# A change to a kernel

A Trainium2 kernel in raw Bass. Each change is traced through the code before it is run; then its result is given, and at the end why.

## The inputs

From the reference program:

~~~python
D_MODEL = 1024
BATCH = 1
SEQ = 512
DEPTH = 1
HEAD_DIM = 64
ATTN_SCALE = HEAD_DIM ** -0.5
SWA_Q_HEADS = 8
SWA_KV_HEADS = 2
SWA_GROUP = SWA_Q_HEADS // SWA_KV_HEADS
SWA_WINDOW = 128
SWA_BLOCK = 128
MOBA_HEADS = 8
MOBA_BLOCK = 256
MOBA_TOPK = 3
MOBA_Q_CHUNK = 32
NUM_BUCKETS = 32
MAX_EXACT = NUM_BUCKETS // 2
MAX_DISTANCE = 2048
N_ATTN_HEADS = SWA_Q_HEADS + MOBA_HEADS
SWA_Q_W = SWA_Q_HEADS * HEAD_DIM
SWA_KV_W = SWA_KV_HEADS * HEAD_DIM
MOBA_W = MOBA_HEADS * HEAD_DIM
N_BRANCHES = 2
IN_WIDTHS = (SWA_Q_W, SWA_KV_W, SWA_KV_W, MOBA_W, MOBA_W, MOBA_W, D_MODEL, D_MODEL)
IN_TOTAL = SWA_Q_W + 2 * SWA_KV_W + 3 * MOBA_W + N_BRANCHES * D_MODEL
D_FF = 4 * D_MODEL
N_MOD = 6
RMS_EPS = 1e-6
DEPTH_2 = 2
N_EVEN = (DEPTH_2 + 1) // 2
N_ODD = DEPTH_2 // 2
MIX_W = D_MODEL
A_WIDTH = MIX_W // 2
A_GROUPS = 8
A_GDIM = A_WIDTH // A_GROUPS
CHUNK = 128
B_WIDTH = MIX_W // 2
B_HEADS = 8
B_HDIM = B_WIDTH // B_HEADS
QBLOCK = 128
C_HEADS = 4
C_V = MIX_W // C_HEADS
def setup_inputs(seed=0):
    out = dict(first_inputs(seed))
    for name, value in second_inputs(seed + 1).items():
        if name != "x":
            out[name + "_2"] = value
    return out
def setup_inputs(seed=0):
    import zlib
    import numpy as np
    out = dict(_drawn_inputs(seed))
    spreads = {}
    factors = {'norm1_g': 7.591,
     'norm2_g': 2.879,
     'attn_sinks': 64.0,
     'sg_ln_g_2': 4.029,
     'sg_ln_b_2': 8.0,
     'sb_q_norm_g_2': 6.675,
     'sb_k_norm_g_2': 6.704,
     'od_conv_b_2': 8.0,
     'od_i_b_2': 64.0,
     'od_out_norm_g_2': 3.662}
    for name, (base, spread) in spreads.items():
        noise = np.random.default_rng([zlib.crc32(name.encode()), seed]).standard_normal(out[name].shape)
        drawn = base * np.exp(spread * noise) if base else spread * noise
        out[name] = jnp.asarray(drawn.astype(out[name].dtype))
    for name, factor in factors.items():
        out[name] = (out[name] * factor).astype(out[name].dtype)
    return out
~~~

## The kernel

This version passes the check below. Parts that the changes do not touch are left out, as marked.

~~~python
from contextlib import ExitStack
import numpy as np
import concourse.bass as bass
from concourse import mybir
P = 128
S = 512
KT = 8
F32 = mybir.dt.float32
F32R = mybir.dt.float32r
ALU = mybir.AluOpType
ACT = mybir.ActivationFunctionType
AX = mybir.AxisListType.X
NEG = -1.0e30
# ... lines 14 to 20 stand in the diff
                  ("mlp0", 8), ("mlp1", 8), ("sinks", 8), ("qn", 1), ("kn", 1), ("convw", 32), ("convb", 8),
                  ("ong", 8), ("ib", 1), ("fb", 1)):
    COLS[_name] = (_at, _at + _n)
# ... lines 24 to 31 stand in the diff
    plan += [("vb", c) for c in range(4)]
    for n, f in enumerate([("qb", n) for n in range(4)] + [("kb", n) for n in range(4)]
                          + [("ga", n) for n in range(8)]):
        plan += [f, ("ada", 16 + 2 * n), ("ada", 17 + 2 * n)]
    plan += [("gb", n) for n in range(8)]
    plan += [("br", n) for n in range(8)] + [("wo", n) for n in range(8)]
    def mlp(tag):
        out = []
        for b in range(4):
# ... lines 41 to 48 stand in the diff
    plan += [("og8", 0)] + [("oqk", n) for n in (0, 4, 1, 5, 2, 6, 3, 7)] + [("ov", c) for c in range(8)]
    plan += [("oo", n) for n in range(8)]
    plan += [("owo", n) for n in range(8)]
    plan += mlp("m2")
    return plan
def build(nc, W, X, CV, PAR, CON, OH, LNG, LNB, SGB, SGW, RB, OUT):
    scr = nc.dram_tensor("bias_scratch", (16, 640), F32)
    plan = chunk_plan()
# ... lines 57 to 59 left out
    with ExitStack() as ctx:
        def sb(name, shape, dt=F32):
            return ctx.enter_context(nc.sbuf_tensor(name, shape, dt))
        def put(eng, fn, waits, sem, by=1):
            for t in waits:
                if t is not None and waited.get((eng, t[0]), 0) < t[1]:
                    waited[(eng, t[0])] = t[1]
                    queue[eng].append(("w", t))
            if sem is None:
                queue[eng].append(("i", fn, None, 0))
                return None
            if sem not in sems:
                sems[sem] = ctx.enter_context(nc.semaphore(sem))
            count[sem] = count.get(sem, 0) + by
            queue[eng].append(("i", fn, sem, by))
            return (sem, count[sem])
        def pe(fn, waits=(), sem=None):
            return put("tensor", fn, waits, sem)
        def act(fn, waits=(), sem="act"):
            return put("scalar", fn, waits, sem)
        def dve(fn, waits=(), sem="dve"):
            return put("vector", fn, waits, sem)
        def pool(fn, waits=(), sem="pool"):
            return put("gpsimd", fn, waits, sem)
        def dma(fn, sem, waits=(), eng="sync"):
            return put(eng, fn, waits, sem, 16)
# ... lines 86 to 91 left out
        con = sb("con", [P, NCON])
        mod = sb("mod", [P, 48])
        gs = sb("gs", [P, 24])
        TMP = sb("TMP", [P, 4, S])
# ... lines 96 to 98 left out
        ARENA = sb("ARENA", [P, ARENA_N])
        PSB = [ctx.enter_context(nc.psum_tensor(f"ps{i}", [P, S], F32)) for i in range(8)]
        bank_free = [()] * 8
        def ps(b, lo=0, hi=S):
            return PSB[b][:, lo:hi]
        def pc(name, j=0):
            return par[:, COLS[name][0] + j:COLS[name][0] + j + 1]
        def cc(name):
            return con[:, CC[name][0]:CC[name][1]]
# ... lines 108 to 110 left out
            def take(self, *shape):
                n = 1
                for d in shape:
                    n *= d
                v = ARENA[:, self.at:self.at + n]
                self.at += n
                assert self.at <= ARENA_N, self.at
                if len(shape) == 2:
                    v = v.rearrange("p (a b) -> p a b", b=shape[1])
                if len(shape) == 3:
                    v = v.rearrange("p (a b c) -> p a b c", b=shape[1], c=shape[2])
                return v
        def r32(ap):
            return ap.bitcast(F32)
# ... lines 125 to 143 left out
        def split_next():
            n = state["split"]
            if n >= len(split_ids):
                return
            i = split_ids[n]
            if i >= state["dma"]:
                return
            state["split"] += 1
            r, s = i % NRAW, n % NHL
            th = act(lambda e: e.activation(WH[:, s, :], RAW[:, r, :], ACT.Copy), [raw_tok[i], hl_free[s]], "w_hi")
            tl = dve(lambda e: e.tensor_tensor(WL[:, s, :], RAW[:, r, :], r32(WH[:, s, :]), ALU.subtract),
                     [th], "w_lo")
            hl_tok[i] = tl
            release(i, tl)
        def take(key):
            i = state["next"]
            assert plan[i] == key, (plan[i], key)
            state["next"] += 1
            while key[0] != "ada" and state["split"] <= split_no[i]:
                assert split_ids[state["split"]] < state["dma"]
                split_next()
            return i
# ... lines 166 to 171 left out
        WIDE, NARROW = (0, 1, 4, 5), (0, 1)
# ... lines 173 to 177 left out
        def gemm(*jobs, mid=None, end_=None):
# ... lines 179 to 184 left out
            for k in range(KT):
                if k == 5 and mid is not None:
                    mid()
                for i, s, b, rhs, _ in run:
                    hi, lo, tok = rhs(k)
# ... lines 190 to 204 left out
        def vgemm(tag, c0, rhs, banks, evac):
            def part(c):
# ... lines 207 to 213 left out
                for tt in range(4):
                    b = banks[tt]
                    for kk in range(2):
                        k = 2 * c + kk
                        hi, lo, tok = rhs(k)
# ... lines 219 to 248 left out
        ones1 = cc("ones")[:, 0:1]
        ident = cc("ident")
        sq_state = {"t": None, "free": None}
        def square_in(k, tok):
# ... lines 253 to 260 left out
        def token_sums(tiles, b, c0):
            for tt in range(4):
                for n, (ap, tok) in enumerate(tiles):
                    t = pe(lambda e, tt=tt, ap=ap, n=n: e.matmul(PSB[b][:, c0 + tt:c0 + tt + 1],
                                                                 ap[:, 128 * tt:128 * tt + 128], ones1,
                                                                 start=(n == 0), stop=(n == len(tiles) - 1)),
                           [tok, t_con, *bank_free[b]], "ss" if tt == 3 and n == len(tiles) - 1 else None)
            return t
# ... lines 269 to 276 left out
        RS = {"at": 0}
# ... lines 278 to 290 left out
        def fold(k, tok, g, dst, waits):
            hi, lo = dst[0][:, k, :], dst[1][:, k, :]
            t2 = act(lambda e: e.activation(hi, XT[:, k, :], ACT.Identity, scale=g(k)), [tok, *waits], "n_hi")
# ... lines 294 to 296 left out
        def folded(out, g, dst, waits, then):
            def f(k, tok):
                out[k] = fold(k, tok, g, dst, waits())
                then(k, tok)
# ... lines 301 to 318 left out
            def f(b, t):
                hi, lo = dst[0][:, k, :], dst[1][:, k, :]
                t2 = act(lambda e: e.activation(hi, ps(b), ACT.Copy), [t, after], "o_hi")
                t3 = dve(lambda e: e.tensor_tensor(lo, ps(b), r32(hi), ALU.subtract), [t2], "o_lo")
                return t2, t3
            return f
        def add_x(k, gcol, xtok, then=None):
            def f(b, t):
                if gcol is None:
                    r = dve(lambda e: e.tensor_tensor(XT[:, k, :], ps(b), XT[:, k, :], ALU.add), [t, xtok[k]], "x")
                else:
                    r = dve(lambda e: e.scalar_tensor_tensor(XT[:, k, :], ps(b), gcol(k), XT[:, k, :],
                                                             ALU.mult, ALU.add), [t, xtok[k]], "x")
                xtok[k] = r
                if then is not None:
                    then(k, r)
                return (r,)
            return f
        mlp_in = {"t": None}
        def mlp(tag, rhs, dst, gcol, xtok, t_read, then, scaled):
            for blk in range(4):
                hid = [None] * KT
                jobs = []
                for n in range(8):
                    def ev(b, t, n=n):
# ... lines 344 to 359 left out
                if blk == 0:
                    gemm(*jobs[0:2], mid=sums if scaled else None, end_=bring if scaled else None)
                for job in jobs[2 if blk == 0 else 0:]:
                    gemm(job)
                mlp_in["t"] = ("mm", count["mm"])
                for n in range(8):
                    gemm(((tag + "o", 8 * blk + n), lambda k: hid[k],
                          add_x(n, gcol, xtok, then if blk == 3 else None)))
                t_read = ("mm", count["mm"])
            return t_read
        t_csb = dma(lambda e: e.dma_start(CSB[:], bass.AP(CV.tensor, CV.offset, [[0, P], [1, 1024]])), "d_c",
                    eng="scalar")
        load_ahead()
# ... lines 373 to 387 stand in the diff
        xs, xn = (ARENA[:, o:o + 4096].rearrange("p (a b) -> p a b", b=S) for o in (2560, 9216))
        sq = [act(lambda e, k=k: e.activation(xs[:, k, :], XT[:, k, :], ACT.Square), [t_x0[k // 2]], "sq") for k in range(KT)]
        n1 = COLS["norm1"][0]
        t_m, h1t = [None] * KT, [None] * KT
        def scale_shift(k):
            ada(8 + k)
            t = ada(k)
            t_m[k] = dve(lambda e: e.scalar_tensor_tensor(gs[:, 8 + k:9 + k], mod[:, 8 + k:9 + k], 1.0,
                                                          par[:, n1 + k:n1 + k + 1], ALU.add, ALU.mult), [t], "g1")
        t = sq[0]
        for k in range(1, KT):
            t = dve(lambda e, k=k: e.tensor_tensor(xs[:, 0, :], xs[:, 0, :], xs[:, k, :], ALU.add), [t, sq[k]], "ssq")
            if k == 3:
                scale_shift(0)
        t = t_xs_end = token_sums([(xs[:, 0, :], t)], 6, 0)
        scale_shift(1)
        nrs = NS[:, 7, 0:4]
        t = dve(lambda e: e.tensor_scalar(nrs, PSB[6][:, 0:4], 1.0 / 1024, EPS, ALU.mult, ALU.add), [t], "rs")
        bank_free[6] = (t,)
        t = act(lambda e: e.activation(nrs, nrs, ACT.Sqrt), [t], "sqrt")
        t = dve(lambda e: e.reciprocal(nrs, nrs), [t], "rs")
        t = spread(nrs, t, 7)
        t_r = act(lambda e: e.activation(SQ[:], ps(7), ACT.Copy), [t], "rb")
# ... lines 411 to 417 stand in the diff
            if 1 <= k < KT - 1:
                scale_shift(k + 1)
            tn = pool(lambda e, k=k: e.tensor_tensor(xn[:, k, :], XT[:, k, :], SQ[:], ALU.mult), [t_r, t_x0[k // 2]], "xn")
            j = tmp()
            hi, lo = A[0][:, k, :], A[1][:, k, :]
            t1 = act(lambda e, k=k, j=j: e.activation(TMP[:, j, :], xn[:, k, :], ACT.Identity, scale=gs[:, 8 + k:9 + k],
                                                      bias=mod[:, k:k + 1]), [tn, t_m[k], *tmp_free[j]], "nrm")
            t2 = act(lambda e, j=j, hi=hi: e.activation(hi, TMP[:, j, :], ACT.Copy), [t1], "n_hi")
            los.append((k, j, hi, lo, t2))
# ... lines 427 to 437 stand in the diff
            t_v = dve(lambda e, lo=lo, hi=hi, n=n: e.tensor_tensor(vbias[0:16, lo:hi], PSB[2 + n][0:16, 0:hi - lo],
                                                                   ohm[0:16, lo:hi], ALU.add), [t, t_oh], "vb_sb")
            bank_free[2 + n] = (t_v,)
        t_scr = dma(lambda e: e.dma_start(scr.ap(), vbias[0:16, :]), "d_scr", [t_v], eng="gpsimd")
        ar = Arena()
        QA = ar.take(4, S)
        KA = ar.take(1, S)
        QB = ar.take(4, S)
        KB = ar.take(4, S)
        VA = ar.take(4, 128)
        VB = ar.take(4, S)
        TR = ar.take(2, S)
# ... lines 450 to 459 left out
            def f(b, t):
                r = act(lambda e: e.activation(dst, ps(b), ACT.Copy), [t, t_arena, t_xs_end], "ev")
                tq[(name, n)] = r
                return (r,)
# ... lines 464 to 475 left out
            t_vb[tt] = act(lambda e: e.activation(VB[:, tt, :], ps(b), ACT.Copy), [t, t_arena], "ev")
# ... lines 477 to 479 left out
        for tt in range(4):
# ... lines 481 to 483 left out
        t_va = act(lambda e: e.activation(VA.rearrange("p a b -> p (a b)"), ps(6), ACT.Copy), [t, t_arena], "ev")
        bank_free[6] = (t_va,)
        fill = []
        def filler(n=1):
            for _ in range(n):
                if fill:
                    fill.pop(0)()
# ... lines 491 to 494 left out
        hs = {}
# ... lines 496 to 509 left out
        def swa_a(h, q, z):
            c, r0 = h % 4, 64 * (h // 4)
            t_T = load_bias(h, q, 256)
            for i in range(4):
                b = 2 + i // 2
                k0 = max(0, 128 * (i - 1))
# ... lines 516 to 582 left out
        OFF = [0, 512, 896, 1152]
        WID = [512, 384, 256, 128]
# ... lines 585 to 641 left out
        def f_gemm(key, rhs, ev):
            return lambda: gemm((key, rhs, ev))
        def f_ada(j):
            def f():
                ada(j)
                t_ada.append(ada(j + 1))
                split_ahead()
# ... lines 649 to 651 left out
            def f(b, t):
                out[n] = act(lambda e: e.activation(dst, ps(b), ACT.Sigmoid), [t, *after], "sg")
                return (out[n],)
            return f
        def keep_ga(n):
            def f(b, t):
                t_ga[n] = act(lambda e: e.activation(XT[:, n, :], ps(b), ACT.Copy), [t, t_xread], "ev")
                return (t_ga[n],)
# ... lines 660 to 699 left out
        ar = Arena()
# ... lines 701 to 705 left out
        mrg = [None] * KT
        xtok = [None] * KT
        for n in range(8):
# ... lines 709 to 711 left out
            for half in range(2):
                b = gbank()
                bb.append(b)
                for k in range(4 * half, 4 * half + 4):
                    hi, lo, tok = att[k]
# ... lines 717 to 728 left out
            t1 = dve(lambda e, n=n, j=j, b=bb[0]: e.tensor_tensor(TMP[:, j, :], ps(b), XT[:, n, :], ALU.mult),
                     [t_a, t_ga[n], *tmp_free[j]], "mrg")
            bank_free[bb[0]] = (t1,)
            xtok[n] = dma(lambda e, n=n: e.dma_start(XT[:, n, :], X[:, S * n:S * n + S]), f"d_x{n}", [t1], eng="gpsimd")
            t2 = dve(lambda e, n=n, j2=j2, b=bb[1]: e.tensor_tensor(TMP[:, j2, :], ps(b), GB[:, n, :], ALU.mult),
                     [t, t_gb[n], *tmp_free[j2]], "mrg")
            bank_free[bb[1]] = (t2,)
            t3 = dve(lambda e, j=j, j2=j2: e.tensor_tensor(TMP[:, j, :], TMP[:, j, :], TMP[:, j2, :], ALU.add),
                     [t2], "mrg")
            tmp_free[j2] = (t3,)
            hi, lo = A[0][:, n, :], A[1][:, n, :]
            t4 = act(lambda e, j=j, hi=hi: e.activation(hi, TMP[:, j, :], ACT.Copy), [t3, t_h1_end], "n_hi")
            t5 = dve(lambda e, j=j, hi=hi, lo=lo: e.tensor_tensor(lo, TMP[:, j, :], r32(hi), ALU.subtract),
                     [t4], "n_lo")
# ... lines 743 to 750 stand in the diff
        n2 = COLS["norm2"][0]
        t_g2 = dve(lambda e: e.scalar_tensor_tensor(gs[:, 16:24], mod[:, 32:40], 1.0, par[:, n2:n2 + 8],
                                                    ALU.add, ALU.mult), [t_mod], "g1")
        sums()
        h2 = norm_x(spread(RS["n"], RS["tn"], 7), lambda k: gs[:, 16 + k:17 + k], lambda k: mod[:, 24 + k:25 + k], B, t_g2, t_br_end)
# ... lines 756 to 759 left out
        def square_both(k, tok):
            square_in(k, tok)
# ... lines 762 to 774 left out
        def sums_both():
# ... lines 776 to 779 left out
            ta = dve(lambda e: e.tensor_scalar(na, PSB[6][:, 0:4], 1.0 / 1024, EPS, ALU.mult, ALU.add), [t], "rs")
# ... lines 781 to 793 left out
        def h3(k):
            return h3t[k]
        ar = Arena()
        QE = ar.take(4, S)
        KE = ar.take(4, S)
        VE = ar.take(4, S)
        MX = ar.take(4, S)
        VG = ar.take(4, S)
        LG, LB = CSB[:, 0:512], CSB[:, 512:1024]
        SW = ar.take(8, 128)
        SBT = ar.take(4, 128)
# ... lines 805 to 813 stand in the diff
        tq = {}
        def keep2(name, n, dst):
            def f(b, t):
                tq[(name, n)] = dve(lambda e: e.tensor_tensor(dst, ps(b), SQ[:], ALU.mult), [t, RS["t"], *t_old], "rr")
                j = tmp()
                hsq[(name, n)] = (j, act(lambda e: e.activation(TMP[:, j, :], dst, ACT.Square),
                                         [tq[(name, n)], *tmp_free[j]], "sq"))
                return (tq[(name, n)],)
            return f
        hsq = {}
        def head_sums(m):
            j, tq_ = hsq[todo[m][0:2]]
            halves = cc("bd")[:, 0:128:64]
# ... lines 827 to 833 stand in the diff
            for m in (2 * c, 2 * c + 1):
                t = head_sums(m)
            h = HN[:, 16 * c:16 * c + 16]
            for m in (2 * c, 2 * c + 1):
                mul, add = todo[m][4:6]
                t = dve(lambda e, m=m, mul=mul, add=add: e.tensor_scalar(HN[:, 8 * m:8 * m + 8], PSB[2][:, 8 * m:8 * m + 8],
                                                                         mul, add, ALU.mult, ALU.add), [t, *t_old], "hn")
            bank_free[2] = (t,)
            t = act(lambda e: e.activation(h, h, ACT.Sqrt), [t], "sqrt")
            return dve(lambda e: e.reciprocal(h, h), [t], "hn")
        def head_apply(c, t):
            for m, b in ((2 * c, 3), (2 * c + 1, 7)):
                name, n, dst, g, *_ = todo[m]
                for tt in range(4):
                    for r0 in (0, 64):
                        v = HN[:, 8 * m + 2 * tt + r0 // 64:8 * m + 2 * tt + r0 // 64 + 1]
                        lhs = bass.AP(v.tensor, v.offset, [v.ap[0], [0, 64]])
                        ts = pe(lambda e, tt=tt, r0=r0, lhs=lhs, b=b: e.matmul(
                            PSB[b][r0:r0 + 64, 128 * tt:128 * tt + 128], lhs, ident, start=True, stop=True),
                            [t, t_con, *bank_free[b]], "spr" if tt == 3 and r0 else None)
                tq[(name, n)] = dve(lambda e, dst=dst, g=g, b=b: e.scalar_tensor_tensor(dst, dst, g, ps(b), ALU.mult, ALU.mult),
                                    [ts], "qkn")
                bank_free[b] = (tq[(name, n)],)
        def scale_x(k):
            xtok[k] = dve(lambda e: e.scalar_tensor_tensor(XT[:, k, :], XT[:, k, :], pc("final", k), ps(6),
                                                           ALU.mult, ALU.mult), [two["r1"]], "x")
        t_vg = [None] * 4
        def ev_vg(tt, b, t):
# ... lines 862 to 868 left out
        def layer_norm():
            for tt in range(4):
# ... lines 871 to 873 left out
                t = dve(lambda e, tt=tt, v=v: e.tensor_scalar(v, v, st[:, tt, 6:7], st[:, tt, 10:11],
                                                              ALU.subtract, ALU.mult), [t], "ln")
                t = dve(lambda e, v=v: e.tensor_tensor(v, v, LG, ALU.mult), [t, t_ev], "ln")
                t_vg[tt] = dve(lambda e, v=v: e.tensor_tensor(v, v, LB, ALU.add), [t], "ln")
        todo = []
        for n in range(4):
            todo += [("eq", n, QE[:, n, :], pc("qn"), 1.0, 64 * EPS), ("ek", n, KE[:, n, :], pc("kn"), 1.0 / 64, EPS)]
        jobs = [((name, n), h3, keep2(name, n, dst)) for name, n, dst, *_ in todo]
        gemm(*jobs[0:2], mid=sums_both, end_=bring_both)
        dma(lambda e: e.dma_start(LG, LNG), "d_ev", [*t_old, two["sq2"]], eng="gpsimd")
        dma(lambda e: e.dma_start(LB, LNB), "d_ev", eng="gpsimd")
# ... lines 885 to 917 stand in the diff
                           [t, RS["tn"], *t_old], "ev")
            return (t_ve[tt],)
        t_mx = [None] * 4
        def spatial():
            for gp in range(4):
                b = gbank()
                for tt in range(4):
                    for g in (2 * gp, 2 * gp + 1):
                        r0 = 64 * (g % 2)
                        last = tt == 3 and g % 2 == 1
                        t = pe(lambda e, b=b, tt=tt, g=g, r0=r0: e.matmul(
                            PSB[b][r0:r0 + 64, 128 * tt:128 * tt + 128], VG[:, tt, 64 * g:64 * g + 64], SW[:, g, :],
# ... lines 930 to 936 left out
        def ev_u(n):
            def f(b, t):
                j = tmp()
                t0 = dve(lambda e: e.tensor_tensor(TMP[:, j, :], ps(b), SQ[:], ALU.mult), [t, RS["t"], *tmp_free[j]], "rr")
                t1 = act(lambda e: e.activation(TMP[:, j, :], TMP[:, j, :], ACT.Gelu_apprx_tanh), [t0], "gelu")
                t2 = dve(lambda e: e.tensor_tensor(TMP[:, j, :], TMP[:, j, :], MX[:, n, :], ALU.mult),
                         [t1, t_mx[n]], "um")
                hi, lo = A[0][:, n, :], A[1][:, n, :]
                t3 = act(lambda e: e.activation(hi, TMP[:, j, :], ACT.Copy), [t2, t_mlp_end], "n_hi")
                t4 = dve(lambda e: e.tensor_tensor(lo, TMP[:, j, :], r32(hi), ALU.subtract), [t3], "n_lo")
                tmp_free[j] = (t4,)
                y[n] = (hi, lo, t4)
                return (t0,)
# ... lines 950 to 975 stand in the diff
                b = st_bank()
                for m, (i, q0, q1, c0) in enumerate(part):
                    t = pe(lambda e, b=b, i=i, q0=q0, q1=q1, c0=c0: e.matmul(
# ... lines 979 to 994 stand in the diff
                      (384, 512, ON, 384)],
                     [(0, 256, U, 1024), (0, 256, ON, 256), (128, 256, ON, 896)]]
            for part, (lo, hi) in zip(parts, PIECES):
                b = st_bank()
                for m, (c0, c1, lhs, l0) in enumerate(part):
                    t = pe(lambda e, b=b, c0=c0, c1=c1, lhs=lhs, l0=l0, m=m, n=len(part): e.matmul(
                        ps(b, c0, c1), lhs, L[:, l0:l0 + c1 - c0], start=(m == 0), stop=(m == n - 1)),
                        [hs[("z", h)], t_con, *(bank_free[b] if m == 0 else ())],
# ... lines 1003 to 1012 stand in the diff
            jobs = [(i, 128 * i, 128 * i + 128, 128 * i) for i in range(4)]
            jobs += [(i, 128 * (i + 1), 512, LATE[i][0]) for i in (0, 1, 2)]
            for m, (i, q0, q1, z0) in enumerate(jobs):
                t = pe(lambda e, m=m, i=i, q0=q0, q1=q1, z0=z0: e.matmul(
                    PSB[b][r0:r0 + 64, q0:q1], VE[:, i, 64 * h:64 * h + 64], ZR[z][:, z0:z0 + q1 - q0],
                    start=(m == 0), stop=(m == 6)),
                    [hs[("z", h)], *t_ve, *(bank_free[b] if m == 0 else ())], "pv" if m == 6 else None)
# ... lines 1020 to 1035 stand in the diff
        t_h3_end = ("mm", count["mm"])
        t_old = [("pv", count["pv"]), ("qk", count["qk"]), ("um", count["um"])]
        h4t, h5t, h6t = [None] * KT, [None] * KT, [None] * KT
        ewo = [(("ewo", n), lambda k: y[k],
                add_x(n, None, xtok, folded(h4t, par_g("mlp0"), B, lambda: (t_par, t_h3_end), square_in))) for n in range(8)]
        gemm(*ewo[0:2])
        for n in range(2, 8):
            gemm(ewo[n])
        t_mlp_end = mlp("m1", lambda k: h4t[k], A, None, xtok, ("mm", count["mm"]),
                        folded(h5t, par_g("mix1"), B, lambda: (mlp_in["t"],), square_in), True)
        def h5(k):
            return h5t[k]
        ar = Arena()
# ... lines 1049 to 1054 left out
        T2 = ar.take(S)
# ... lines 1056 to 1060 left out
        ar.at = at0
        WR = ar.take(2, 1280)
# ... lines 1063 to 1092 left out
            def f(b, t):
                q = n // 4
                j = tmp()
                tc = dve(lambda e: e.tensor_tensor(CT[:, q, 3:515], ps(b), SQ[:], ALU.mult),
                         [t, t_pad, RS["t"], *ct_free[q], *t_old], "rr")
                t = act(lambda e: e.activation(TMP[:, j, :], CT[:, q, 3:515], ACT.Identity, scale=pc("convw", 4 * n + 3),
                                               bias=pc("convb", n)), [tc, *tmp_free[j]], "cv0")
                conv_at[n] = (j, t)
                return (tc,)
# ... lines 1102 to 1118 left out
        def ev_vo(half):
            def f(tt, b, t):
                r = act(lambda e, n=RS["n"]: e.activation(VO[:, tt, 512 * half:512 * half + 512], ps(b), ACT.Identity,
                                                          scale=n[:, tt:tt + 1]), [t, RS["tn"], *t_old], "ev")
                t_vo[half][tt] = r
                return (r,)
# ... lines 1125 to 1127 left out
        cs_free = [()] * 2
# ... lines 1129 to 1131 left out
            def f(b, t):
                o = OG[:, n % 4, :]
                t = dve(lambda e: e.tensor_tensor(o, ps(b), SQ[:], ALU.mult), [t, RS["t"], *og_free[n % 4], *t_old], "rr")
                t_og[n] = act(lambda e: e.activation(o, o, ACT.Sigmoid), [t], "sg")
                return (t,)
            gemm((("oo", n), h5, f))
        def ml_a(h, q):
            W = WR[:, q, :]
# ... lines 1140 to 1142 left out
            t_dm = dve(lambda e: e.tensor_tensor(dm, nv, bcast(cc("cmask"), 4), ALU.add),
                       [t_nm[h], t_con, *tmp_free[j]], "dm")
# ... lines 1145 to 1152 left out
            for i in range(4):
# ... lines 1154 to 1159 left out
                if i != 2:
                    lo, hi = ((0, 512), (512, 896), (896, 1280))[min(i, 2)]
                    c0 = 64 if i == 3 else 0
                    ts = dve(lambda e, b=b, lo=lo, hi=hi, c0=c0: e.scalar_tensor_tensor(
# ... lines 1164 to 1166 left out
        def ml_b(h, q):
            ts = hs[("w", h)]
            W = WR[:, q, :]
            sq_t = []
            for e_, b in ((0, 5), (1, 7)):
                for i in range(4):
                    l = VO[:, i, 256 * h + 128 * e_:256 * h + 128 * e_ + 128]
                    t = pe(lambda e, b=b, i=i, l=l: e.matmul(
                        ps(b, 128 * i, 512), l, W[:, OFF[i]:OFF[i] + WID[i]], start=(i == 0), stop=(i == 3)),
                        [ts, *t_vo[0], *(t_vo[1] if h >= 2 else ()), *(bank_free[b] if i == 0 else ())],
                        "nd" if i == 3 else None)
                j = tmp()
                tc = act(lambda e, e_=e_, b=b: e.activation(HT[:, e_, :], ps(b), ACT.Copy), [t, *ht_free["t"]], "num")
# ... lines 1180 to 1206 stand in the diff
            t = dve(lambda e: e.reciprocal(c[:, 16:20], c[:, 16:20]), [t], "hd")
# ... lines 1208 to 1213 stand in the diff
            cs_free[q] = (tf,)
            for e_ in range(2):
                k = 2 * h + e_
                j = tmp()
# ... lines 1218 to 1224 left out
                t3 = act(lambda e, j=j, hi=hi: e.activation(hi, TMP[:, j, :], ACT.Copy), [t2, t_mlp_end], "n_hi")
# ... lines 1226 to 1241 left out
        for i in range(4):
            for c0, src in ((0, LI), (16, FX)):
                t = pe(lambda e, i=i, b=b, c0=c0, src=src: e.transpose(
                    PSB[b][:, c0 + 4 * i:c0 + 4 * i + 4], src[0:4, 128 * i:128 * i + 128], con[0:4, 0:4]),
                    [hs["rows"], t_con, *bank_free[b]], "tr" if i == 3 and c0 else None)
        t_ac = dve(lambda e, b=b: e.tensor_copy(acol, PSB[b][:, 0:16]), [t], "ac")
        t_em = act(lambda e, b=b: e.activation(emc, PSB[b][:, 16:32], ACT.Exp), [t, t_ac], "em")
        bank_free[b] = (t_ac, t_em)
        for h in range(4):
            b = gbank()
            t = pe(lambda e, b=b, h=h: e.matmul(ps(b), con[0:4, CC["sel"][0] + 128 * h:CC["sel"][0] + 128 * h + 128],
# ... lines 1253 to 1258 stand in the diff
            part()
        ml_a(1, 1)
        ring["banks"] = NARROW
        state["late"] = True
        for h in range(4):
            ml_b(h, h % 2)
# ... lines 1265 to 1273 stand in the diff
        t_h5_end = ("mm", count["mm"])
        def store_x(k, tok):
            dma(lambda e: e.dma_start(OUT[:, S * k:S * k + S], XT[:, k, :]), "d_out", [tok])
        owo = [(("owo", n), lambda k: y[k], add_x(n, None, xtok, folded(h6t, par_g("mlp1"), B, lambda: (t_h5_end,), square_in)))
               for n in range(8)]
        gemm(*owo[0:2])
        for n in range(2, 8):
            gemm(owo[n])
        mlp("m2", lambda k: h6t[k], A, None, xtok, ("mm", count["mm"]), store_x, True)
# ... lines 1283 to 1285 left out
        def program(name):
            def body(eng):
                for item in queue[name]:
                    if item[0] == "w":
                        eng.wait_ge(sems[item[1][0]], item[1][1])
# ... lines 1291 to 1300 left out
def constants():
    con = np.zeros((P, NCON), np.float32)
    i = np.arange(P)
    con[:, 0:128] = np.eye(P)
    con[:, 128:256] = 1.0
    con[:, 256:384] = (i[:, None] // 64 == i[None, :] // 64)
    con[:, 384:512] = (i[:, None] >= i[None, :])
    con[:, 512:640] = (i[:, None] <= i[None, :])
# ... lines 1309 to 1314 stand in the diff
    large = 16 + (np.log(nf / np.float32(16)) / np.float32(np.log(128.0)) * np.float32(16)).astype(np.int32)
    bucket = np.where(n < 16, n, np.minimum(large, 31))
    oh = np.zeros((48, 640), np.float32)
    oh[bucket, np.arange(640)] = 8.0
    oh[0:32, dist < 0] = 0.0
    oh[32:48, dist < 0] = NEG
    oh[32:40, dist >= 128] = NEG
    return con, oh
def kernel(**inputs):
    import concourse.bacc as bacc
    from concourse.bass_utils import run_bass_kernel_spmd
    v = {k: np.asarray(a) for k, a in inputs.items()}
# ... lines 1327 to 1334 left out
    ev, od = v["ev_w_in_2"][0], v["od_w_in_2"][0]
# ... lines 1336 to 1345 left out
    plan = chunk_plan()
    W = np.empty((len(plan), 128, 1024), np.float32)
# ... lines 1348 to 1376 left out
    con, oh = constants()
# ... lines 1378 to 1395 left out
~~~

## The check

Each version is built for the chip and then run in the instruction-level simulator with its race detector on. The run must end, and the outputs must be finite and agree with the reference within bounds. A version can fail by a data race, a semaphore race, a deadlock, NaN or inf, wrong values, a read of memory that it has not written, or a refusal by the build. The simulator fills memory that was never written with NaN and refuses most reads of bytes that still belong to an earlier tile.

## Change 1, to the kernel above

~~~diff
--- before.py
+++ after.py
@@ -14,7 +14,7 @@
 EPS = 1e-6
 NRAW = 4
 NHL = 3
-ARENA_N = 17056
+ARENA_N = 16800
 COLS = {}
 _at = 0
 for _name, _n in (("ada_b", 48), ("norm1", 8), ("norm2", 8), ("final", 8), ("mix0", 8), ("mix1", 8),
@@ -24,8 +24,9 @@
     _at += _n
 NPAR = _at
 CC = {"ident": (0, 128), "ones": (128, 256), "bd": (256, 384), "U": (384, 512), "tri": (512, 640),
-      "cmask": (640, 768), "sel": (768, 1280)}
-NCON = 1280
+      "cmask": (640, 768), "sel": (768, 1280), "smask": (1280, 1408), "pick": (1408, 1411)}
+NCON = 1412
+NCON0 = 256
 def chunk_plan():
     plan = [("qa", 0), ("qa", 1)] + [("ada", j + d) for j in range(8) for d in (8, 0)]
     plan += [("qa", 2), ("qa", 3), ("ka", 0), ("va", 0)]
@@ -41,8 +42,8 @@
             out += [(tag + "i", 8 * b + n) for n in range(8)] + [(tag + "o", 8 * b + n) for n in range(8)]
         return out
     plan += mlp("m0")
-    plan += [("eq", 0), ("ek", 0), ("eq", 1), ("ek", 1)] + [("evg", c) for c in range(4)]
-    plan += [("eq", 2), ("ek", 2), ("eq", 3), ("ek", 3)] + [("ev", c) for c in range(4)]
+    plan += [("eq", 0), ("ek", 0)] + [("evg", c) for c in range(4)] + [("eq", 1), ("ek", 1)]
+    plan += [("ev", c) for c in range(4)] + [("eq", 2), ("ek", 2), ("eq", 3), ("ek", 3)]
     plan += [("eu", n) for n in range(4)]
     plan += [("ewo", n) for n in range(8)]
     plan += mlp("m1")
@@ -373,15 +374,12 @@
         t_par = dma(lambda e: e.dma_start(par[:], PAR), "d_par", eng="scalar")
         t_x0 = [dma(lambda e, k=k: e.dma_start(XT[:, k:k + 2, :].rearrange("p k s -> p (k s)"), X[:, S * k:S * k + 2 * S]),
                     f"d_in{k}", eng="scalar") for k in range(0, KT, 2)]
-        t_con = dma(lambda e: e.dma_start(con[:], CON), "d_con", eng="scalar")
+        t_con = dma(lambda e: e.dma_start(con[:, 0:NCON0], CON[:, 0:NCON0]), "d_con", eng="scalar")
         ar = Arena()
         oh = ar.take(640)
         ohm = ar.take(640)
         rbt = ar.take(16)
         vbias = ar.take(640)
-        t_oh = dma(lambda e: e.dma_start(oh[0:32, :], OH[0:32]), "d_oh", eng="scalar")
-        t_oh = dma(lambda e: e.dma_start(ohm[0:16, :], OH[32:48]), "d_oh", eng="scalar")
-        t_oh = dma(lambda e: e.dma_start(rbt[0:32, :], RB), "d_oh", eng="scalar")
         t_cs = act(lambda e: e.activation(CSB[:], CSB[:], ACT.Silu), [t_csb], "cs")
         A, B = RA
         qa_at = [take(("qa", n)) for n in range(2)]
@@ -411,7 +409,8 @@
         bank_free[7] = (t_r,)
         los = []
         def low(k, j, hi, lo, t):
-            t = pool(lambda e: e.tensor_tensor(lo, TMP[:, j, :], r32(hi), ALU.subtract), [t], "h1_lo")
+            put_on, sem = (pool, "h1_lo") if k < 5 else (dve, "n_lo")
+            t = put_on(lambda e: e.tensor_tensor(lo, TMP[:, j, :], r32(hi), ALU.subtract), [t], sem)
             tmp_free[j] = (t,)
             h1t[k] = (hi, lo, t)
         for k in range(KT):
@@ -427,11 +426,16 @@
             if k:
                 low(*los.pop(0))
         low(*los.pop(0))
+        split_next()
         t_xn_end = t1
         t_xread = tn
         sq_state["free"] = tn
         def h1(k):
             return h1t[k]
+        t_oh = dma(lambda e: e.dma_start(oh[0:32, :], OH[0:32]), "d_oh", [t_m[KT - 2]], eng="gpsimd")
+        t_oh = dma(lambda e: e.dma_start(ohm[0:16, :], OH[32:48]), "d_oh", [t_m[KT - 2]], eng="gpsimd")
+        t_oh = dma(lambda e: e.dma_start(rbt[0:32, :], RB), "d_oh", [t_m[KT - 2]], eng="gpsimd")
+        t_con = dma(lambda e: e.dma_start(con[:, NCON0:], CON[:, NCON0:]), "d_con2", eng="gpsimd")
         for n, (lo, hi) in enumerate(((0, 512), (512, 640))):
             t = pe(lambda e, lo=lo, hi=hi, n=n: e.matmul(PSB[2 + n][0:16, 0:hi - lo], rbt[0:32, :], oh[0:32, lo:hi],
                                                          start=True, stop=True), [t_oh], "vb")
@@ -743,8 +747,10 @@
             tmp_free[j] = (t5,)
             mrg[n] = (hi, lo, t5)
         t_br_end = ("mm", count["mm"])
-        for n in range(8):
-            gemm((("wo", n), lambda k: mrg[k], add_x(n, lambda k: mod[:, 16 + k:17 + k], xtok, square_in)))
+        wo = [(("wo", n), lambda k: mrg[k], add_x(n, lambda k: mod[:, 16 + k:17 + k], xtok, square_in)) for n in range(8)]
+        gemm(*wo[0:2])
+        for n in range(2, 8):
+            gemm(wo[n])
         t_wo_end = ("mm", count["mm"])
         def par_g(name):
             return lambda k: pc(name, k)
@@ -805,9 +811,10 @@
         st = ar.take(4, 16)
         HN = ar.take(64)
         Z01 = ar.take(2, 1280)
-        SP = ar.take(2, 1280)
-        Z2 = VG.rearrange("p a b -> p (a b)")[:, 0:1280]
-        ZR = [Z01[:, 0, :], Z01[:, 1, :], Z2]
+        SP0 = ar.take(1280)
+        at = 4 * 4 * S
+        ZR = [Z01[:, 0, :], Z01[:, 1, :], ARENA[:, at:at + 1280]]
+        SPR = [SP0, ARENA[:, at + 1280:at + 2560]]
         t_old = [("mrg", count["mrg"]), t_pv_end, t_qk_end]
         def bcast(ap, n):
             return bass.AP(ap.tensor, ap.offset, [ap.ap[0], [0, n], ap.ap[1]])
@@ -827,7 +834,7 @@
             for tt in range(4):
                 t = pe(lambda e, tt=tt: e.matmul(PSB[2][:, 8 * m + 2 * tt:8 * m + 2 * tt + 2],
                                                  TMP[:, j, 128 * tt:128 * tt + 128], halves, start=True, stop=True),
-                       [tq_, t_con, *(bank_free[2] if m == 0 else ())], "ss" if tt == 3 else None)
+                       [tq_, t_con, *(bank_free[2] if m % 2 == 0 else ())], "ss" if tt == 3 else None)
             tmp_free[j] = (t,)
             return t
         def head_norm(c):
@@ -885,33 +892,19 @@
         dma(lambda e: e.dma_start(SW.rearrange("p a b -> p (a b)"), SGW), "d_ev", eng="gpsimd")
         t_ev = dma(lambda e: e.dma_start(SBT.rearrange("p a b -> p (a b)"), SGB), "d_ev", eng="gpsimd")
         t_sw = dve(lambda e: e.tensor_tensor(SW, SW, bcast(cc("tri"), 8), ALU.mult), [t_ev, t_con], "sw")
-        gemm(jobs[2])
+        evg = vgemm("evg", 0, h3, None, ev_vg)
+        evg[0]()
+        t = head_norm(0)
         scale_x(0)
-        t = head_norm(0)
-        gemm(jobs[3])
+        evg[1]()
         head_apply(0, t)
         scale_x(1)
-        evg = vgemm("evg", 0, h3, None, ev_vg)
-        evg[0]()
-        t = head_norm(1)
-        evg[1]()
-        head_apply(1, t)
         scale_x(2)
-        scale_x(3)
         evg[2]()
         evg[3]()
-        gemm(jobs[4])
+        gemm(jobs[2])
         layer_norm()
-        gemm(jobs[5])
-        scale_x(4)
-        gemm(jobs[6])
-        t = head_norm(2)
-        scale_x(5)
-        gemm(jobs[7])
-        head_apply(2, t)
-        scale_x(6)
-        scale_x(7)
-        bank_free[6] = (xtok[7],)
+        gemm(jobs[3])
         t_ve = [None] * 4
         def ev_ve(tt, b, t):
             t_ve[tt] = act(lambda e, n=RS["n"]: e.activation(VE[:, tt, :], ps(b), ACT.Identity, scale=n[:, tt:tt + 1]),
@@ -950,26 +943,33 @@
             return f
         spatial()
         t_spg = ("spg", count["spg"])
-        t = head_norm(3)
+        t = head_norm(1)
         ring["banks"] = NARROW
         state["late"] = True
-        fill += vgemm("ev", 0, h3, WIDE, ev_ve) + [f_gemm(("eu", n), h3, ev_u(n)) for n in range(4)]
-        fill[0:1] = [fill[0], lambda t=t: head_apply(3, t)]
+        ev = vgemm("ev", 0, h3, WIDE, ev_ve)
+        def f_norm(c):
+            return lambda: head_apply(c, head_norm(c))
+        def f_scale(k0):
+            def f():
+                for k in range(k0, min(k0 + 3, KT)):
+                    scale_x(k)
+                bank_free[6] = (xtok[k],)
+            return f
+        eq, eu = [lambda m=m: gemm(jobs[m]) for m in range(8)], [f_gemm(("eu", n), h3, ev_u(n)) for n in range(4)]
+        during = [[ev[0], lambda t=t: head_apply(1, t), ev[1], f_scale(3)], [ev[2], ev[3], f_scale(6)], [eq[4], eq[5]],
+                  [f_norm(2), eq[6]], [eq[7]], [f_norm(3), eu[0]], [eu[1]], [eu[2]], [eu[3]], []]
         LATE = {0: (512, 384), 2: (896, 128), 1: (1024, 256)}
         PIECES = [(0, 512), (512, 1024), (1024, 1280)]
         z_free = [(), (), (t_spg, *t_mx)]
+        sp_free = [(), (t_spg, *t_mx)]
         st_ring = {"n": 0}
         def st_bank():
             b = (2, 3, 7)[st_ring["n"] % 3]
             st_ring["n"] += 1
             return b
-        def diag_select(buf, tok, fill_value):
-            d = buf[:, 0:512].rearrange("p (a b) -> p a b", a=4)
-            return pool(lambda e: e.affine_select(out=d, in_=d, compare_op=ALU.is_gt, fill=fill_value, base=0,
-                                                  pattern=[[0, 4], [1, 128]], channel_multiplier=-1), [tok], "sel")
         def st_a(h, q, z):
             c, r0 = h // 2, 64 * (h % 2)
-            Z, L = ZR[z], SP[:, q, :]
+            Z, L = ZR[z], SPR[q]
             parts = [[(i, 128 * i, 128 * i + 128, 128 * i) for i in range(4)],
                      [(0, 128, 512, 0), (2, 384, 512, 384)], [(1, 256, 512, 0)]]
             for part, (lo, hi) in zip(parts, PIECES):
@@ -979,16 +979,21 @@
                         ps(b, c0, c0 + q1 - q0), KE[r0:r0 + 64, c, 128 * i:128 * i + 128], QE[r0:r0 + 64, c, q0:q1],
                         start=True, stop=True), [tq[("eq", c)], tq[("ek", c)], *(bank_free[b] if m == 0 else ())],
                         "qk" if m == len(part) - 1 else None)
-                tz = act(lambda e, b=b, lo=lo, hi=hi: e.activation(Z[:, lo:hi], ps(b, 0, hi - lo), ACT.Copy),
-                         [t, *z_free[z]], "z")
-                bank_free[b] = (tz,)
-            t = dve(lambda e: e.scalar_tensor_tensor(L, Z, -1.0, Z, ALU.mult, ALU.min), [tz], "sp")
-            t = act(lambda e: e.activation(L, L, ACT.Exp), [t], "exp")
+                if lo == 0:
+                    zd, pd = Z[:, 0:512].rearrange("p (a b) -> p a b", a=4), ps(b).rearrange("p (a b) -> p a b", a=4)
+                    tz = dve(lambda e, zd=zd, pd=pd: e.tensor_tensor(zd, pd, bcast(cc("smask"), 4), ALU.add),
+                             [t, t_con, *z_free[z]], "z")
+                    bank_free[b] = (tz,)
+                    ta = act(lambda e: e.activation(L[:, 0:512], Z[:, 0:512], ACT.Abs), [tz, *sp_free[q]], "abs")
+                else:
+                    ta = act(lambda e, b=b, lo=lo, hi=hi: e.activation(L[:, lo:hi], ps(b, 0, hi - lo), ACT.Abs), [t], "abs")
+                    tz = dve(lambda e, b=b, lo=lo, hi=hi: e.tensor_copy(Z[:, lo:hi], ps(b, 0, hi - lo)), [ta], "z")
+                    bank_free[b] = (tz,)
+            t = act(lambda e: e.activation(L, L, ACT.Exp, scale=-1.0), [ta], "exp")
             t = act(lambda e: e.activation(L, L, ACT.Ln, bias=1.0), [t], "ln1")
-            t = dve(lambda e: e.scalar_tensor_tensor(L, Z, 0.0, L, ALU.max, ALU.add), [t], "sp")
-            hs[("z", h)] = diag_select(L, t, 0.0)
+            hs[("z", h)] = dve(lambda e: e.scalar_tensor_tensor(L, Z, 0.0, L, ALU.max, ALU.add), [t, tz], "sp")
         def st_b(h, q, z):
-            Z, L = ZR[z], SP[:, q, :]
+            Z, L = ZR[z], SPR[q]
             U, ON = cc("U"), cc("ones")
             parts = [[(0, 512, U, 0)],
                      [(0, 512, U, 512), (0, 384, ON, 128), (128, 384, ON, 1024), (256, 384, ON, 896),
@@ -1003,10 +1008,9 @@
                         "suf" if m == len(part) - 1 else None)
                 td = dve(lambda e, b=b, lo=lo, hi=hi: e.tensor_tensor(Z[:, lo:hi], Z[:, lo:hi], ps(b, 0, hi - lo),
                                                                       ALU.subtract), [t], "zd")
-                if lo == 0:
-                    ts = diag_select(Z, td, NEG)
                 bank_free[b] = (td,)
-            hs[("z", h)] = act(lambda e: e.activation(Z, Z, ACT.Exp), [ts, td], "exp")
+            sp_free[q] = (t,)
+            hs[("z", h)] = act(lambda e: e.activation(Z, Z, ACT.Exp), [td], "exp")
         def st_c(h, q, z):
             r0 = 64 * (h % 2)
             b = 6
@@ -1020,16 +1024,16 @@
             z_free[z] = (t,)
             return b, t
         for n in range(10):
+            if 1 <= n <= 8:
+                st_b(n - 1, (n - 1) % 2, (n - 1) % 3)
             if n < 8:
                 st_a(n, n % 2, n % 3)
-            filler((3, 2, 1, 0, 1, 0, 1, 0, 1, 0)[n])
-            if 1 <= n <= 8:
-                st_b(n - 1, (n - 1) % 2, (n - 1) % 3)
+            for f in during[n]:
+                f()
             if n >= 2:
                 b, t = st_c(n - 2, n % 2, (n - 2) % 3)
                 if n % 2 == 1:
                     close(A, y, b, t, 4 + (n - 2) // 2, t_mlp_end)
-        filler(len(fill))
         ring["banks"] = WIDE
         state["late"] = False
         split_ahead()
@@ -1180,27 +1184,38 @@
                 tq_ = act(lambda e, j=j, b=b: e.activation(TMP[:, j, :], ps(b), ACT.Square), [*tmp_free[j]], "sq")
                 bank_free[b] = (tq_,)
                 sq_t.append((j, tq_, tc))
-            for tt in range(4):
-                for i in range(tt + 1):
-                    w = W[:, OFF[i] + 128 * (tt - i):OFF[i] + 128 * (tt - i) + 128]
-                    t = pe(lambda e, tt=tt, i=i, w=w: e.matmul(PSB[6][:, tt:tt + 1], w, ones1, start=(i == 0),
-                                                               stop=(i == tt)),
-                           [t_con, *(bank_free[6] if tt == 0 else ())], "nd" if tt == 3 and i == 3 else None)
+            pick = cc("pick")
+            for i in range(4):
+                t = pe(lambda e, i=i: e.matmul(PSB[4][0:2, 128 * i:512], pick[:, 0:2], W[:, OFF[i]:OFF[i] + WID[i]],
+                                               start=(i == 0), stop=False),
+                       [t_con, *(bank_free[4] if i == 0 else ())], "nd" if i == 3 else None)
             w_free[q] = (t,)
             hs[("n", h)] = sq_t
         def ml_b2(h, q):
+            pick = cc("pick")
             sq_t = hs[("n", h)]
-            t = token_sums([(TMP[:, j, :], tok) for j, tok, _ in sq_t], 6, 4)
-            for j, _, _ in sq_t:
+            for m, (j, tok, _) in enumerate(sq_t):
+                t = pe(lambda e, j=j, m=m: e.matmul(PSB[4][0:2, :], pick[:, 1:3], TMP[:, j, :], start=False, stop=(m == 1)),
+                       [tok], "ss")
                 tmp_free[j] = (t,)
+            t = act(lambda e: e.activation(T2[0:2, :], PSB[4][0:2, :], ACT.Copy), [t, *dr_free["t"]], "dr")
+            bank_free[4] = (t,)
+            hs[("d", h)] = t
+        def ml_b3(h, q):
+            sq_t = hs[("n", h)]
+            for tt in range(4):
+                t = pe(lambda e, tt=tt: e.transpose(PSB[4][:, 2 * tt:2 * tt + 2], T2[0:2, 128 * tt:128 * tt + 128],
+                                                    con[0:2, 0:2]), [hs[("d", h)], *bank_free[4]], "tr" if tt == 3 else None)
+            dr_free["t"] = (t,)
             c = cs8[:, q, :]
             em = emc.rearrange("p (a b) -> p a b", b=4)[:, :, h]
-            t = dve(lambda e: e.tensor_copy(c[:, 0:8], PSB[6][:, 0:8]), [t, *cs_free[q]], "hd")
-            bank_free[6] = (t,)
-            t = dve(lambda e: e.scalar_tensor_tensor(c[:, 8:12], c[:, 0:4], -1.0, c[:, 0:4], ALU.mult, ALU.max), [t], "hd")
+            den, ssq = c[:, 0:8:2], c[:, 1:8:2]
+            t = dve(lambda e: e.tensor_copy(c[:, 0:8], PSB[4][:, 0:8]), [t, *cs_free[q]], "hd")
+            bank_free[4] = (t,)
+            t = dve(lambda e: e.scalar_tensor_tensor(c[:, 8:12], den, -1.0, den, ALU.mult, ALU.max), [t], "hd")
             t = dve(lambda e: e.tensor_tensor(c[:, 8:12], c[:, 8:12], em, ALU.max), [t, t_em], "hd")
             t = dve(lambda e: e.reciprocal(c[:, 12:16], c[:, 8:12]), [t], "hd")
-            t = dve(lambda e: e.tensor_tensor(c[:, 16:20], c[:, 4:8], c[:, 12:16], ALU.mult), [t], "hd")
+            t = dve(lambda e: e.tensor_tensor(c[:, 16:20], ssq, c[:, 12:16], ALU.mult), [t], "hd")
             t = dve(lambda e: e.tensor_tensor(c[:, 16:20], c[:, 16:20], c[:, 12:16], ALU.mult), [t], "hd")
             t = dve(lambda e: e.tensor_scalar(c[:, 16:20], c[:, 16:20], 1.0 / 256, EPS, ALU.mult, ALU.add), [t], "hd")
             t = act(lambda e: e.activation(c[:, 16:20], c[:, 16:20], ACT.Sqrt), [t], "sqrt")
@@ -1208,6 +1223,7 @@
             t = dve(lambda e: e.tensor_tensor(c[:, 20:24], c[:, 16:20], c[:, 12:16], ALU.mult), [t], "hd")
             hs[("f", h)] = (t, sq_t[0][2], sq_t[1][2])
         ht_free = {"t": ()}
+        dr_free = {"t": ()}
         def ml_c(h, q):
             t, *t_num = hs[("f", h)]
             tf = spread(cs8[:, q, 20:24], t, 4)
@@ -1253,6 +1269,7 @@
                                                 T2[0:4, :], start=True, stop=True), [hs["rows"], t_con, *bank_free[b]], "bc")
             t_nm[h] = act(lambda e, b=b, h=h: e.activation(NMB[:, h, :], ps(b), ACT.Copy), [t, *t_old], "nm")
             bank_free[b] = (t_nm[h],)
+        dr_free["t"] = (t,)
         t_cv_end = ("cv", count["cv"])
         ml_a(0, 0)
         for part in vgemm("ov", 4, h5, None, ev_vo(1)):
@@ -1265,9 +1282,10 @@
             og(2 * h)
             ml_b2(h, h % 2)
             og(2 * h + 1)
-            ml_c(h, h % 2)
+            ml_b3(h, h % 2)
             if h < 2:
                 ml_a(h + 2, h % 2)
+            ml_c(h, h % 2)
         state["late"] = False
         ring["banks"] = WIDE
         split_ahead()
@@ -1309,6 +1327,8 @@
     con[:, 640:768] = np.where(i[:, None] <= i[None, :], 0.0, NEG)
     for h in range(4):
         con[h, 768 + 128 * h:896 + 128 * h] = 1.0
+    con[:, 1280:1408] = np.where(i[:, None] < i[None, :], 0.0, NEG)
+    con[:, 1408], con[:, 1410] = 1.0, 1.0
     dist = np.arange(640) - 127
     n = np.maximum(dist, 0)
     nf = np.maximum(n, 1).astype(np.float32)
~~~

### Trace

1. Hunks in order.
 - `ARENA_N` 17056 to 16800; `NCON` 1280 to 1412; new `smask`, `pick`; `NCON0`.
 - Plan: `evg` before `eq 1`, `ev` before `eq 2`.
 - `con` load split over `d_con` and `d_con2`; the `oh` DMAs move to gpsimd.
 - `low` puts k≥5 on vector under `n_lo`; one extra `split_next()`.
 - `wo` 0 and 1 are paired.
 - `SP` becomes `SP0` plus a slice of ARENA; `head_sums` waits on bank 2 at even m.
 - The even layer is reordered (`during`); `st_a` uses a mask add and Abs instead of affine_select.
 - `ml_b`/`ml_b2`/`ml_b3` build den and ssq in PSUM bank 4, through `T2`, then transpose; `ml_c` moves after `ml_a`.

2. Space. `con` grows by 132 words and ARENA shrinks by 256, so SBUF use falls by 496 bytes per partition. Even arena: five buffers of 2048 = 10240, SW to 11264, SBT to 11776, st and HN to 11904, Z01 to 14464, SP0 to 15744. That is below 16800. The early `xn` ends at 13312. The odd and attention arenas have takes in left-out lines, so their totals cannot be formed.

3. Split `con`. Which readers could touch columns 0:256 having waited only on `d_con2`? In the printed lines `ident` and `ones` are PE operands, and PE meets the first token in `token_sums(..., 6, 0)`, emitted before the reassignment. Columns 256 on (`bd`, `U`, `tri`, `cmask`, `sel`, `smask`, `pick`) are read under the new `t_con`. The constants fill 1408 and 1410 with 1.0, leaving 1409 and 1411 zero. Both halves are written before their readers.

4. `oh` DMAs. They target words 0:1296; `xs` is 2560:6656 and `xn` 9216:13312, so nothing overlaps. Three DMAs share `d_oh`; the last token is 48, the full sum, so an intermediate count cannot satisfy it. `t_m[6]` is set in the loop at k=5, before use.

5. `low` on vector. `n_lo` is a vector semaphore elsewhere and `h1_lo` stays pool only. The token goes into `h1t[k]` and `tmp_free[j]`, so both readers follow the right engine.

6. Extra `split_next()`. Could it overwrite a live WH slot? `take(("qa",1))` leaves split at 2; the visible `ada` callers take keys that do not split. The extra call does split 2, slot 2 of 3, which is unused so far. If qa 2 is not yet loaded, `if i >= state["dma"]: return` ends it. Whether gemm then splits further without checking is in left-out lines.

7. Plan against takes. Emission gives eq0, ek0, evg 0-3, eq1, ek1, ev 0-3 (n=0: two, n=1: two), eq2, ek2 at n=2, eq3 at n=3, ek3 at n=4, eu0 at n=5 to eu3 at n=8. This is the plan's order. The `wo` pair keeps wo0, wo1.

8. Are Q and K normalised before use? st_a(2) needs c=1: `head_apply(1, t)` runs at n=0. st_a(4) needs c=2: `f_norm(2)` at n=3. st_a(6) needs c=3: `f_norm(3)` at n=5. VE is complete at n=1 and st_c(0) starts at n=2. Each wait names a token already emitted, so no cycle of waits forms.

9. Bank 6. scale_x reads it for k=0..2 early, 3..5 at n=0, 6..7 at n=1, and then `bank_free[6] = (xtok[k],)` holds xtok[7]. The first st_c is at n=2 and waits on it.
 - Banks 2, 3, 7: head_norm(2) writes bank 2 at m=4, where the new `m % 2 == 0` adds the wait on the last st_a/st_b reader.
 - While `ev` holds 0, 1, 4, 5, no gemm is emitted (`eq[4]` comes after `ev[3]`).

10. TMP slots of hsq. eq4 and eq5 take two of four, freed in head_norm(2) before eq6; eq6 and eq7 take two, freed at n=5 before eu0. `close` at n=3 lies between; its body is left out, but four slots leave room.

11. Overlay. `at` = 4·4·512 = 8192, the start of VG. ZR[2] is 8192:9472, SPR[1] is 9472:10752, so 512 words of SW are covered. Is SW still being read? `sp_free = [(), (t_spg, *t_mx)]`, and the abs of piece 0 waits on it; spatial's matmuls are the readers. ACT pieces 1 and 2 write L later on that FIFO queue. For SP0 the ACT write waits `tz`, on vector, which already waited `t_old`.

12. Z and L reuse. st_a(n) uses z=n%3; its prior reader st_c(n-3) was emitted in iteration n-1, so `z_free` is set, and DVE now waits on it. q=n%2: st_b(n-2) in iteration n-1 sets `sp_free[q]`. The DVE read-after-write on Z, which the Trainium skill's Vector page says the pipeline drain does not make safe, has `[t, tz]`.

13. PSUM readers in st_a. For pieces 1 and 2 ACT reads the bank, then the DVE copy waits `[ta]`; two engines never read one bank together. `bank_free[b] = (tz,)` implies both are finished.

14. Mask values. Masked z is -1e30: Abs 1e30, Exp(-1e30)=0, Ln(0+1)=0, max(z,0)+0 = 0, the old fill for L. Z minus the suffix stays about -1e30, and Exp gives 0. `i[:, None] < i[None, :]` keeps k<q, as the old is_gt on q−p did. Nothing becomes inf.

15. Bank 4 accumulation. Matmul i writes PSB[4][0:2, 128i:512], widths 512, 384, 256, 128, equal to WID. The first has start=True over the whole bank, the rest accumulate. pick 0:2 = [1,0] puts den in row 0; pick 1:3 = [0,1] adds the squares to row 1. Between them `og(2 * h)` is a gemm on NARROW banks 0, 1, so no other start clears bank 4's bits, a hazard the PSUM page of the Trainium skill warns of.
 - ACT copies after the last `ss`; the transposes wait `bank_free[4]`; the DVE copy frees it; ml_c's spread uses it next.
 - Transposes give den at even and ssq at odd columns, matching `c[:, 0:8:2]` and `c[:, 1:8:2]`.

16. `T2`. ACT writes T2[0:2] after `dr_free`, first the last `bc` matmul, later the last transpose. Does WR, taken after `ar.at = at0`, cover T2? The definition of `at0` is left out. If T2 were under WR, W would be corrupted.

17. ml_c after ml_a(h+2). `w_free[q]` is set in ml_b, cs8[q] is not touched by the printed ml_a lines, and HT is read by ml_c before ml_b(h+1).

18. Weighing. No printed line yields a fault. Unproved from the print are T2 against `at0`, the odd and attention arena totals, and gemm's splitting. The riskiest new access is SPR[1] over SW, closed by `sp_free = [(), (t_spg, *t_mx)]`. A pass is expected; if it fails, corrupted W through T2 is the likeliest way.

Verdict before the run: it passes the check (chance of passing: 77 in 100).

### Result

The version passed the check.

## Why change 1 passed

A near version failed with a data race:

~~~text
PsumBankConflict: PSUM bank conflict (core 0): DVE READ(ps2) and the earlier PE WRITE(ps2) both use PSUM bank 2, partitions 0-31, and nothing orders them: the earlier instruction is PE instruction #3547 and engine DVE is only synchronized with PE instructions through #3537.
Prior Instruction I-9954 :  PE Matmult out=[dt.float32@ps2_set+44:[[512, 128], [1, 2]]] in=[dt.float32@con_set+256:[[1412, 128], [64, 2]], dt.float32@TMP_set+1792:[[2048, 128], [1, 128]]] start_tensor_calc=True stop_tensor_calc=True tile_size=(128, 128) tile_position=(0, 0) 
[cut]
~~~

From that version to this one:

~~~diff
--- before.py
+++ after.py
@@ -835,5 +835,5 @@
                 t = pe(lambda e, tt=tt: e.matmul(PSB[2][:, 8 * m + 2 * tt:8 * m + 2 * tt + 2],
                                                  TMP[:, j, 128 * tt:128 * tt + 128], halves, start=True, stop=True),
-                       [tq_, t_con, *(bank_free[2] if m == 0 else ())], "ss" if tt == 3 else None)
+                       [tq_, t_con, *(bank_free[2] if m % 2 == 0 else ())], "ss" if tt == 3 else None)
             tmp_free[j] = (t,)
             return t
~~~

The riskiest place is bank 2. `f_norm(2)` now runs inside the head loop, in `during[3]`, so the sums for m=4 and 5 follow `st_a(3)`. Three calls of `st_bank` per `st_a` or `st_b` make piece 0 always bank 2, where `pd` is read by the vector mask add.

In the near version only m=0 waited on `bank_free[2]`. The message's write at ps2+44 is 8·5+2·2, so m=5, tt=2. Counting PE back from #3547: two more matmuls of m=5, four of m=4, one of piece 2 and two of piece 1 reach #3537, piece 0's last `qk`. That is the token the mask add waits on, so the DVE read is likely `st_a(3)`'s piece 0; the printed message does not give the DVE instruction.

`m % 2 == 0` puts `bank_free[2]`, then that read's `tz`, before m=4; m=5 follows on PE. The old order had no such reader: each `head_norm` was followed by `head_apply`, whose matmuls wait on a vector result later than the bank's read, before the next `head_norm`.

The message gives the checker's rule. The Trainium skill's PSUM page says a PE write and a DVE read of one bank and quadrant at the same time collide, which a missing wait allows; the near version on a chip: not run.

The trace in hindsight. The forecast was right. Step 9 decided it: it names bank 2, m=4 and the added wait on the last `st_a`/`st_b` reader, which is exactly what the near version lacked. Step 18, though, ranks `SPR[1]` over `SW` as the riskiest access; the near run points at bank 2 instead. Steps 2, 6, 10 and 16 rest partly on left-out lines: the odd and attention arena totals, splitting in `gemm`, the body of `close`, and `T2` against `at0`. The pass settles these for the simulator only.

To carry over. When sums into a shared PSUM bank move into a loop that rotates through that bank, check that each new group's first matmul waits on the bank's last reader, and not the first group alone.
